# A change to a kernel

A Trainium2 kernel in Tile. Each change is traced through the code before it is run; then its result is given, and at the end why.

## The inputs

From the reference program:

~~~python
D_MODEL = 1024
BATCH = 1
SEQ = 1024
DEPTH = 2
N_A_LAYERS = DEPTH // 2
N_B_LAYERS = DEPTH - N_A_LAYERS
A_HEADS = 16
A_HEAD_DIM = D_MODEL // A_HEADS
A_QKV_WIDTH = 3 * A_HEADS * A_HEAD_DIM
Q_BLOCK = 128
B_GROUPS = ((128, 1), (512, 4), (2048, 16))
B_N_GROUPS = len(B_GROUPS)
B_HEADS_PER_GROUP = 8
B_HEAD_DIM = 64
B_WINDOW_STEPS = 128
B_Q_WIDTH = B_N_GROUPS * B_HEADS_PER_GROUP * B_HEAD_DIM
B_OUT_WIDTH = B_HEADS_PER_GROUP * B_HEAD_DIM
B_KV_WIDTH = 2 * B_Q_WIDTH
ALIBI_TOTAL_HEADS = B_N_GROUPS * B_HEADS_PER_GROUP
D_FF = 2816
CONV_WIDTH = 3
RMS_EPS = 1e-6
kernel_name = "yoco_fox_dilated_convffn_hybrid"
_drawn_inputs = setup_inputs
def setup_inputs(seed: int = 0) -> dict:
    key = jax.random.key(seed)
    ks = jax.random.split(key, 16)
    f32 = jnp.float32
    def nrm(k, shape, fan_in):
        return jax.random.normal(k, shape, f32) * (fan_in ** -0.5)
    def gain(k, shape):
        return 1.0 + 0.05 * jax.random.normal(k, shape, f32)
    return {
        "x": jax.random.normal(ks[0], (BATCH, SEQ, D_MODEL), f32),
        "a_w_in": nrm(ks[1], (N_A_LAYERS, D_MODEL, A_QKV_WIDTH + A_HEADS), D_MODEL),
        "a_b_f": 2.0 + 0.1 * jax.random.normal(ks[2], (N_A_LAYERS, A_HEADS), f32),
        "a_w_out": nrm(ks[3], (N_A_LAYERS, A_HEADS * A_HEAD_DIM, D_MODEL), A_HEADS * A_HEAD_DIM),
        "b_w_q": nrm(ks[4], (N_B_LAYERS, D_MODEL, B_Q_WIDTH), D_MODEL),
        "b_w_out": nrm(ks[5], (N_B_LAYERS, B_OUT_WIDTH, D_MODEL), B_OUT_WIDTH),
        "kv_norm_g": gain(ks[6], (D_MODEL,)),
        "w_kv": nrm(ks[7], (D_MODEL, B_KV_WIDTH), D_MODEL),
        "mix_norm_g": gain(ks[8], (DEPTH, D_MODEL)),
        "ffn_norm_g": gain(ks[9], (DEPTH, D_MODEL)),
        "ffn_w_up": nrm(ks[10], (DEPTH, D_MODEL, 2 * D_FF), D_MODEL),
        "ffn_conv_w": nrm(ks[11], (DEPTH, CONV_WIDTH, 2 * D_FF), CONV_WIDTH),
        "ffn_conv_b": 0.02 * jax.random.normal(ks[12], (DEPTH, 2 * D_FF), f32),
        "ffn_w_down": nrm(ks[13], (DEPTH, D_FF, D_MODEL), D_FF),
        "final_norm_g": gain(ks[14], (D_MODEL,)),
    }
def setup_inputs(seed=0):
    import zlib
    import numpy as np
    out = dict(_drawn_inputs(seed))
    spreads = {}
    factors = {'kv_norm_g': 3.212, 'ffn_conv_b': 2.865}
    for name, (base, spread) in spreads.items():
        noise = np.random.default_rng([zlib.crc32(name.encode()), seed]).standard_normal(out[name].shape)
        drawn = base * np.exp(spread * noise) if base else spread * noise
        out[name] = __import__('jax').numpy.asarray(drawn.astype(out[name].dtype))
    for name, factor in factors.items():
        out[name] = (out[name] * factor).astype(out[name].dtype)
    return out
~~~

## The kernel

This version passes the check below. Parts that the changes do not touch are left out, as marked.

~~~python
from contextlib import ExitStack, nullcontext
import concourse.bass as bass
import concourse.tile as tile
from concourse import mybir
from concourse.masks import make_identity
from concourse._compat import with_exitstack
F32 = mybir.dt.float32
F32R = mybir.dt.float32r
I32 = mybir.dt.int32
AF = mybir.ActivationFunctionType
ALU = mybir.AluOpType
PSUM = bass.MemoryType.PSUM
DRAM = bass.MemoryType.DRAM
P = 128
S = 1024
D = 1024
KD = D // P
KH = KD // 2
NB = S // P
H2 = 512
D_FF = 2816
NF = D_FF // P
EPS = 1e-6
BIG = 1.0e30
INIT = 3.0e38
A_HEADS = 16
DILS = (1, 4, 16)
NG = len(DILS)
HPG = 8
CHUNKS = (2,) * 9 + (4,)
RATIO_A = 1.0
RATIO_B = 1.5
def slope(g, h):
    return float(2.0 ** (-8.0 * (g * HPG + h + 1) / (NG * HPG)))
def half(hf):
    return slice(hf * H2, (hf + 1) * H2)
def halves(t):
    return t[:, half(0)], t[:, half(1)]
@with_exitstack
def trunk(ctx, tc, x, a_w_in, a_b_f, a_w_out, b_w_q, b_w_out, kv_norm_g, w_kv,
# ... lines 41 to 45 left out
    def pool(stack, name, bufs=1, **kw):
        return stack.enter_context(tc.tile_pool(name=name, bufs=bufs, reuse_waits="tile", **kw))
    const = pool(ctx, "const")
    dram = pool(ctx, "dram", space=DRAM)
    wp = pool(ctx, "wp")
    yp = pool(ctx, "yp")
    pmm = pool(ctx, "pmm", bufs=2, space=PSUM)
    ident = const.tile([P, P], F32, name="ident")
    make_identity(nc, ident)
    ones = const.tile([P, 1], F32, name="ones")
    nc.gpsimd.memset(ones, 1.0)
    x_sp = dram.tile([KD, P, S], F32, name="x_sp")
    o_sp = dram.tile([KD, 2, P, S], F32, name="o_sp")
    conv_sp = dram.tile([P, 4, 2 * NF], F32, name="conv_sp")
    aug = dram.tile([A_HEADS, 2, 4, S], F32, name="aug")
    yh = yp.tile([P, KD, S], F32R, name="yh")
    yl = yp.tile([P, KD, S], F32R, name="yl")
    def load_half(src, nk, cols, gain=None):
        raw, wh, wl = (wp.tile([P, H2], dt, name=n, bufs=b)[:, :nk * cols].rearrange(
            "p (k c) -> p k c", k=nk)
            for n, dt, b in (("wraw", F32, 3), ("wh", F32R, 6), ("wl", F32R, 6)))
        nc.sync.dma_start(raw, src)
        if gain is not None:
            nc.gpsimd.tensor_tensor(out=raw, in0=raw,
                                    in1=gain.unsqueeze(2).to_broadcast([P, nk, cols]),
                                    op=ALU.mult)
        nc.scalar.copy(wh, raw)
        nc.vector.tensor_tensor(out=wl, in0=raw, in1=wh.bitcast(F32), op=ALU.subtract)
        return [(wh[:, k], wl[:, k]) for k in range(nk)]
    def load_cols(w, c0, cols=P, gain=None):
        v = w.rearrange("(k p) c -> p k c", p=P)
        nk = v.shape[1]
        step = H2 // cols if cols >= P else nk
        res = []
        for k in range(0, nk, step):
            n = min(step, nk - k)
            res += load_half(v[:, k:k + n, c0:c0 + cols], n, cols,
                             None if gain is None else gain[:, k:k + n])
        return res
    def mm3(ps, terms):
        n = len(terms)
        for i, ((ah, al), (bh, bl)) in enumerate(terms):
            nc.tensor.matmul(ps, ah, bh, start=(i == 0), stop=False)
            nc.tensor.matmul(ps, ah, bl, start=False, stop=False)
            nc.tensor.matmul(ps, al, bh, start=False, stop=(i == n - 1))
            yield 3 * ps.shape[1]
    def project(ps, w, hf):
        sl = half(hf)
        yield from mm3(ps, [(w[k], (yh[:, k, sl], yl[:, k, sl])) for k in range(len(w))])
    def stream(tasks):
        w = None
        for i, (load, body) in enumerate(tasks):
            w = w or load()
            ahead = tasks[i + 1][0]() if i + 1 < len(tasks) else None
            yield from body(w)
            w = ahead
    def run(gen):
        for _ in gen:
            pass
    def weave(main, filler, ratio, ready=lambda: True):
        due = 0.0
        done = False
        for c in main:
            due = due + c * ratio if ready() else 0.0
            while due > 0 and not done:
                f = next(filler, None)
                done = f is None
                due -= f or 0
        while not done:
            done = next(filler, None) is None
    def split(h, l, src):
        nc.scalar.copy(h, src)
        return nc.vector.tensor_tensor(out=l, in0=src, in1=h.bitcast(F32), op=ALU.subtract).ins
    def rstd(r, ms, t):
        nc.scalar.activation(r, ms, AF.Sqrt)
        nc.vector.reciprocal(r, r)
        nc.vector.scalar_tensor_tensor(out=t, in0=r, scalar=-0.5, in1=r,
                                       op0=ALU.mult, op1=ALU.mult)
        nc.vector.tensor_tensor(out=t, in0=t, in1=ms, op=ALU.mult)
        nc.vector.scalar_tensor_tensor(out=r, in0=t, scalar=1.5, in1=r,
                                       op0=ALU.add, op1=ALU.mult)
    def mean_sq(ms, ss):
        nc.vector.tensor_scalar(out=ms, in0=ss, scalar1=1.0 / D, scalar2=EPS,
                                op0=ALU.mult, op1=ALU.add)
    def square_sums(fp, xT, hf, ds):
        acc, free = halves(fp.tile([P, S], F32, name="ca" if hf else "cg"))
        sq = [half_tile(fp) for _ in range(2)]
        for d in ds:
            nc.scalar.activation(sq[d % 2] if d else acc, xT[:, d, half(hf)], AF.Square)
            if d:
                nc.vector.tensor_tensor(out=acc, in0=acc, in1=sq[d % 2], op=ALU.add)
        return acc, free
    def token_rstd(fp, ps, xT, hf, sums=None):
        acc, free = sums or square_sums(fp, xT, hf, range(KD))
        for b in range(4):
            ins = nc.tensor.matmul(ps[:, b:b + 1], acc[:, b * P:(b + 1) * P], ones,
                                   start=True, stop=True)
        ms, r, t = (fp.tile([P, 4], F32, name=n, bufs=2) for n in ("nms", "nr", "nt"))
        mean_sq(ms, ps[:, 0:4])
        rstd(r, ms, t)
        return r, free, ins.ins
    def feature_rstd(fp, psum, xT, hf, sums=None):
        rt, r, first = token_rstd(fp, psum(), xT, hf, sums)
        ps = psum()
        for b in range(4):
            ins = nc.tensor.transpose(ps[:, b * P:(b + 1) * P],
                                      rt[:, b:b + 1].to_broadcast([P, P]), ident)
        nc.scalar.copy(r, ps)
        return r, (first, ins.ins)
    def gained(y, xT, gain, ds, sl):
        if gain is None:
            return [xT[:, d, sl] for d in ds]
        for i, d in enumerate(ds):
            nc.scalar.activation(y[i], xT[:, d, sl], AF.Identity, scale=gain[:, d:d + 1])
        return y
    def normed(y, xT, gain, d, sl, r):
        if gain is None:
            nc.vector.tensor_tensor(out=y, in0=xT[:, d, sl], in1=r, op=ALU.mult)
        else:
            nc.vector.scalar_tensor_tensor(out=y, in0=xT[:, d, sl], scalar=gain[:, d:d + 1],
                                           in1=r, op0=ALU.mult, op1=ALU.mult)
    def half_tile(fp):
        return fp.tile([P, H2], F32, name="u", bufs=4)
    def mid_tile(fp, name):
        return fp.tile([P, S], F32R, name=name, bufs=3)
    def norm_half(fp, psum, xT, gain, hf, raw):
        sl = half(hf)
        xg = gained(raw[KH:], xT, gain, range(KH, KD), sl)
        r, _ = feature_rstd(fp, psum, xT, hf)
        for k in range(KH):
            normed(raw[k], xT, gain, k, sl, r)
        for k in range(KH):
            nc.gpsimd.tensor_tensor(out=raw[KH + k], in0=xg[k], in1=r, op=ALU.mult)
        for d in range(KD):
            split(yh[:, d, sl], yl[:, d, sl], raw[d])
    def transposed_pv(ap, ptr, po, v, cells, groups):
        tp = ptr.tile([P, H2], F32, name="tp")
        pt = ap.tile([P, 2, H2], F32R, name="pt", bufs=3)
        flat = [c for g in groups for c in g[2]]
        runs = []
        for i, c in enumerate(flat):
            if c is not None:
                nc.tensor.transpose(tp[:, i * P:(i + 1) * P], c, ident)
            if runs and runs[-1][0] == (c is None):
                runs[-1][2] = (i + 1) * P
            else:
                runs.append([c is None, i * P, (i + 1) * P])
        for empty, a, b in runs:
            if empty:
                nc.gpsimd.memset(pt[:, :, a:b].bitcast(F32), 0.0)
            else:
                split(pt[:, 0, a:b], pt[:, 1, a:b], tp[:, a:b])
        for i, (kb, col, _) in enumerate(groups):
            for hl in range(2):
                first, last = cells
                nc.tensor.matmul(po[:, col:col + 2 * P], v(kb),
                                 pt[:, hl, i * 2 * P:(i + 1) * 2 * P],
                                 start=(first and i == 0 and hl == 0),
                                 stop=(last and i == len(groups) - 1 and hl == 1))
        yield 1000 * len(groups)
    def softmax(t, sc_cuts, masks, nm, l, rl):
        for ci, ((sc, a, b), m) in enumerate(zip(sc_cuts, masks)):
            nc.vector.tensor_tensor_reduce(
                out=t[:, a:b], in0=sc, in1=m, scale=1.0,
                scalar=INIT if ci == 0 else nm[ci - 1], op0=ALU.add, op1=ALU.min,
                accum_out=nm[ci])
        n = sc_cuts[-1][2]
        nc.scalar.activation(t[:, :n], t[:, :n], AF.Exp, bias=nm[len(sc_cuts) - 1],
                             scale=-1.0, accum_out=l)
        nc.vector.reciprocal(rl, l)
        nc.gpsimd.tensor_scalar(out=t[:, :n], in0=t[:, :n], scalar1=rl, scalar2=1.0,
                                op0=ALU.mult, op1=ALU.mult)
    def add_parts(dst, po, tmp, view=lambda t: t):
        nc.scalar.copy(tmp, po[64:P])
        nc.vector.tensor_tensor(out=dst, in0=view(po[0:64]), in1=view(tmp), op=ALU.add)
    w_in = a_w_in[0]
    def forget_gate(gp, w):
        z = gp.tile([A_HEADS, S], F32, name="z")
        e = gp.tile([A_HEADS, S], F32, name="e")
        one = gp.tile([A_HEADS, S], F32, name="one")
        nc.gpsimd.memset(one, 1.0)
        for hf in range(2):
            ps = pmm.tile([P, H2], F32, name="mm")
# ... lines 229 to 233 left out
        nc.vector.scalar_tensor_tensor(out=e, in0=z, scalar=0.0, in1=e,
                                       op0=ALU.min, op1=ALU.subtract)
        nc.vector.tensor_tensor_scan(out=z, data0=one, data1=e, initial=0.0,
                                     op0=ALU.mult, op1=ALU.add)
        ch = gp.tile([A_HEADS, S], F32R, name="ch")
        cl = gp.tile([A_HEADS, S], F32R, name="cl")
        split(ch, cl, z)
        nh = gp.tile([A_HEADS, S], F32, name="e")
        nl = gp.tile([A_HEADS, S], F32, name="z")
# ... lines 243 to 248 left out
    def head_tiles_a(hp, u):
        heads = []
        for j in range(2):
            t = [hp.tile([P, S], F32R, name=f"{n}{j}") for n in ("s1", "s2", "m1", "m2")]
            nc.sync.dma_start(t[1][64:68].bitcast(F32), aug[2 * u + j, 0])
            nc.sync.dma_start(t[3][64:68].bitcast(F32), aug[2 * u + j, 1])
            heads.append(t)
        return heads
    def project_q_a(heads, w):
        for hf in range(2):
            sl = half(hf)
            ps = pmm.tile([P, H2], F32, name="mm")
            yield from project(ps, w, hf)
            for j, (s1, s2, m1, m2) in enumerate(heads):
                pj = ps[64 * j:64 * j + 64]
                nc.scalar.activation(s1[0:64, sl], pj, AF.Copy, scale=-0.125)
                nc.vector.scalar_tensor_tensor(out=s1[64:P, sl], in0=pj, scalar=-0.125,
                                               in1=s1[0:64, sl].bitcast(F32),
                                               op0=ALU.mult, op1=ALU.subtract)
                nc.vector.tensor_copy(s2[0:64, sl], s1[0:64, sl])
    def project_k_a(heads, w):
        for hf in range(2):
            sl = half(hf)
            ps = pmm.tile([P, H2], F32, name="mm")
            yield from project(ps, w, hf)
            for j, (s1, s2, m1, m2) in enumerate(heads):
                pj = ps[64 * j:64 * j + 64]
                split(m1[0:64, sl], m2[0:64, sl], pj)
                nc.vector.tensor_copy(m1[64:P, sl], m1[0:64, sl])
    def project_v_a(vs, hf, w):
        for b in range(4):
            ps = pmm.tile([P, H2], F32, name="mm")
            sl = slice((4 * hf + b) * P, (4 * hf + b + 1) * P)
            yield from mm3(ps[:, :2 * P],
                           [((yh[:, k, sl], yl[:, k, sl]), w[k]) for k in range(KD)])
            for i in range(2):
                src = ps[:, i * P:(i + 1) * P].rearrange("p (j d) -> p j d", j=2)
                split(vs[i][:, b, :, 0:64], vs[i][:, b, :, 64:P], src)
    def scores_a(ap, psc, head, qg):
        s1, s2, m1, m2 = head
        probs = []
        for i in (2 * qg, 2 * qg + 1):
            n = (i + 1) * P
            qs = slice(i * P, n)
            if n > H2 or i == 2 * qg:
                t = ap.tile([P, S], F32, name="t", bufs=4)
            else:
                t = t[:, H2:]
            nm = ap.tile([P, 4], F32, name="nm", bufs=6)
# ... lines 298 to 300 left out
            for c0, c1 in cuts:
                sc = psc.tile([P, H2], F32, name="sc")
                w = max(c1 - c0, 2 * P)
                nc.tensor.matmul(sc[:, :w], s1[:, qs], m1[:, c0:c0 + w], start=True, stop=False)
                nc.tensor.matmul(sc[:, :w], s2[:68, qs], m2[:68, c0:c0 + w],
                                 start=False, stop=True)
                scs.append((sc[:, :c1 - c0], c0, c1))
                yield 2 * w
# ... lines 309 to 313 left out
    def attend_a(ap, ps_, u, heads, v, last):
        psc, ptr, pov = ps_
        def values(qg, j, probs, o):
            po = pov.tile([P, H2], F32, name="po")
# ... lines 318 to 326 left out
            tmp = ap.tile([P, 2 * P], F32, name="otmp", bufs=1)
# ... lines 328 to 330 left out
        waiting = None
        for qg in range(4):
            o = ap.tile([P, 2 * P], F32, name="o", bufs=2)
# ... lines 334 to 340 left out
    QW = NG * HPG * 64
    def by_residue(g, hf):
        d = DILS[g]
        n = S // d
        if d == 1:
            return (lambda t: t), (lambda t: t[:, half(hf)])
        return (lambda t: t.rearrange("p (t r) -> p r t", r=d),
                lambda t: t.rearrange("p (r t) -> p r t", r=d)[:, :, hf * (n // 2):
                                                               (hf + 1) * (n // 2)])
    def in_order(g, t, m):
        d = DILS[g]
        if d == 1:
            return t[:, half(m)]
        return t.rearrange("p (t r) -> p r t", r=d)[:, m * d // 2:(m + 1) * d // 2, :]
    def residues(g):
        d = DILS[g]
        return lambda t: t if d == 1 else t.rearrange("p (r t) -> p r t", r=d // 2)
    def project_v_b(vT, v, g, ptr, w, banks):
        for hf in range(2):
            src, dst = by_residue(g, hf)
            ps = banks(hf)
            yield from project(ps, w, hf)
            nc.scalar.copy(dst(vT), src(ps))
            yield 0
        for b4 in range(2):
            tp = ptr.tile([P, H2], F32, name="tp")
            for b in range(4):
                nc.tensor.transpose(tp[:, b * P:(b + 1) * P],
                                    vT[:, (4 * b4 + b) * P:(4 * b4 + b + 1) * P], ident)
            dst = v[:, 4 * b4:4 * b4 + 4]
            split(dst[:, :, :, 0:64], dst[:, :, :, 64:P],
                  tp.rearrange("p (b j d) -> p b j d", b=4, j=2))
    def project_q_b(heads, g, w, banks):
        for hf in range(2):
            src, dst = by_residue(g, hf)
            ps = banks(hf)
            yield from project(ps, w, hf)
            for j, (s1, m1, m2) in enumerate(heads):
                pj = src(ps[64 * j:64 * j + 64])
                nc.scalar.activation(dst(s1[0:64]), pj, AF.Copy, scale=-0.125)
                nc.vector.scalar_tensor_tensor(out=dst(s1[64:P]), in0=pj, scalar=-0.125,
                                               in1=dst(s1[0:64]).bitcast(F32),
                                               op0=ALU.mult, op1=ALU.subtract)
            yield 0
    def project_k_b(heads, g, w, banks):
        for hf in range(2):
            src, dst = by_residue(g, hf)
            ps = banks(hf)
            yield from project(ps, w, hf)
            for j, (s1, m1, m2) in enumerate(heads):
                split(dst(m1[0:64]), dst(m2[0:64]), src(ps[64 * j:64 * j + 64]))
            yield 0
        for s1, m1, m2 in heads:
            nc.vector.tensor_copy(m1[64:P], m1[0:64])
            nc.vector.tensor_copy(m2[64:P], m2[0:64])
    def scores_b(ap, psc, p, g, j, head, nm, ls, m):
        s1, m1, m2 = head
        bias = ap.tile([P, 2 * P], F32, name="bias", bufs=2)
        nc.gpsimd.tensor_scalar(out=bias[:, :P] if g == 2 else bias,
                                in0=dist2 if g == 2 else dist, scalar1=float(DILS[g]),
                                scalar2=slope(g, 2 * p + j), op0=ALU.mult, op1=ALU.mult)
        rl = ap.tile([P, 4], F32, name="rl", bufs=2)
        cell = {}
        for b in range(4 * m, 4 * m + 4):
# ... lines 405 to 407 left out
            sc = psc.tile([P, H2], F32, name="sc")
            qs = slice(b * P, (b + 1) * P)
            ks = slice(ws * P, (ws + 2) * P)
            nc.tensor.matmul(sc[:, :2 * P], s1[:, qs], m1[:, ks], start=True, stop=False)
            nc.tensor.matmul(sc[:, :2 * P], s1[:, qs], m2[:, ks], start=False, stop=True)
            c0 = (lo - ws) * P
            t = ap.tile([P, 2 * P], F32, name="t", bufs=8)
# ... lines 415 to 422 left out
    def attend_b(ap, ps_, p, g, heads, v, og, nm, ls, each_half):
        psc, ptr, pov = ps_
        def values(m, j, cell):
            js = slice(64 * j, 64 * j + 64)
            po = pov.tile([P, H2], F32, name="po")
# ... lines 428 to 434 left out
            for bi, bank in enumerate(banks):
                groups = [(kb, (q - f) * P, [cell.get((kb, q)), cell.get((kb, q + 1))])
                          for kb, q in bank]
                yield from transposed_pv(ap, ptr, po, lambda kb: v[:, kb, j],
                                         (bi == 0, bi == len(banks) - 1), groups)
            tmp = ap.tile([P, H2], F32, name="otmp", bufs=1)
# ... lines 441 to 443 left out
        waiting = None
# ... lines 445 to 451 left out
    def merge_b(ap, psc, ls, os, hf):
        sl = half(hf)
        lt = []
        for g in range(NG):
            tp = psc.tile([P, H2], F32, name="sc")
# ... lines 457 to 459 left out
            for i, b in enumerate(blocks):
                if i % 4 == 0:
                    lx = ap.tile([P, 4, 2, 64], F32, name="lx", bufs=2)
# ... lines 463 to 467 left out
                if g == 0:
                    nc.tensor.transpose(tp[:, i * P:(i + 1) * P], lb, ident)
                elif g == 1:
                    nc.tensor.transpose(tpr[:, i], lb, ident)
                else:
                    for r in range(2):
                        nc.tensor.matmul(tpr[:, 2 * b + r], lb,
                                         ident[:, 64 * r + 32 * hf:64 * r + 32 * hf + 32],
                                         start=True, stop=True)
            lt.append(tp)
        mx = ap.tile([P, 4, 2, 64], F32, name="lx", bufs=2).rearrange("p b j d -> p (b j d)")
        e = [ap.tile([P, H2], F32, name=f"e{g}") for g in range(NG)]
# ... lines 480 to 482 left out
        for g in range(NG):
            nc.vector.tensor_tensor(out=e[g], in0=lt[g], in1=mx, op=ALU.subtract)
            nc.scalar.activation(e[g], e[g], AF.Exp)
        nc.gpsimd.tensor_tensor(out=mx, in0=e[0], in1=e[1], op=ALU.add)
        nc.gpsimd.tensor_tensor(out=mx, in0=mx, in1=e[2], op=ALU.add)
        for i in range(4):
            c = slice(i * P, (i + 1) * P)
            nc.vector.reciprocal(mx[:, c], mx[:, c])
        for g in range(NG):
            eng = nc.gpsimd if g == 0 else nc.vector
            eng.tensor_tensor(out=e[g], in0=os[g][:, sl], in1=e[g], op=ALU.mult)
        nc.vector.tensor_tensor(out=e[1], in0=e[1], in1=e[2], op=ALU.add)
        nc.vector.tensor_tensor(out=e[0], in0=e[0], in1=e[1], op=ALU.add)
        nc.vector.tensor_tensor(out=e[0], in0=e[0], in1=mx, op=ALU.mult)
        return e[0]
    placed = []
    def emit_o(ap, k, c, o, last):
        sl = slice(c * 2 * P, (c + 1) * 2 * P)
        if last:
            split(yh[:, k, sl], yl[:, k, sl], o)
            placed.append((k, c))
            return
        parts = [ap.tile([P, 2 * P], F32R, name=n) for n in ("oh", "ol")]
        split(*parts, o)
        for i, t in enumerate(parts):
            nc.sync.dma_start(o_sp[k, i][:, sl], t.bitcast(F32))
    def reload(xT, n):
        for hf in range(2):
            sl = half(hf)
            for k in range(n):
                nc.sync.dma_start(yh[:, k, sl].bitcast(F32), o_sp[k, 0][:, sl])
                nc.sync.dma_start(yl[:, k, sl].bitcast(F32), o_sp[k, 1][:, sl])
            for d in range(KD):
                nc.sync.dma_start(xT[:, d, sl], x_sp[d][:, sl])
    def blocks_done(gen):
        d = 0
        for n in gen:
            if n == 0:
                yield d
                d += 1
    def out_proj(w_out, hf, xT):
        def body(d, w):
            ps = pmm.tile([P, H2], F32, name="mm")
            yield from project(ps, w, hf)
            nc.vector.tensor_tensor(out=xT[:, d, half(hf)], in0=ps, in1=xT[:, d, half(hf)],
                                    op=ALU.add)
            yield 0
        return stream([(lambda d=d: load_cols(w_out, d * P), lambda w, d=d: body(d, w))
                       for d in range(KD)])
    def sides(y3):
        lo, hi, t0, t1 = slice(0, KH), slice(KH, KD), half(0), half(1)
        res = {n: (yh[:, k, t], yl[:, k, t])
               for n, k, t in (("B11", lo, t0), ("T1", lo, t1), ("B21", hi, t0), ("B22", hi, t1))}
        for n in ("T2", "T3", "T4"):
            res[n] = tuple(y3.tile([P, KH, H2], F32R, name=n + p) for p in "hl")
        return res
    def first_half(fp, psum, xT, gain, B, raw):
        norm_half(fp, psum, xT, gain, 0, raw)
        for k in range(KH):
            nc.gpsimd.tensor_tensor(out=raw[KH + k], in0=raw[KH + k], in1=raw[k],
                                    op=ALU.subtract)
            for n, src in (("T2", raw[k]), ("T4", raw[KH + k])):
                nc.sync.dma_start(B[n][1][:, k].bitcast(F32), src)
    def second_half(fp, psum, xT, gain, B, raw, sums):
        sl = half(1)
        b11, diff = (B[n][1].bitcast(F32) for n in ("T2", "T4"))
        b12, b22 = raw[:KH], gained(raw[KH:], xT, gain, range(KH, KD), sl)
        r, steps = feature_rstd(fp, psum, xT, 1, sums)
        def part(n, k, src):
            return split(B[n][0][:, k], B[n][1][:, k], src)
        for k in range(KH):
            normed(b12[k], xT, gain, k, sl, r)
        for k in range(KH):
            t1 = half_tile(fp)
            nc.vector.tensor_tensor(out=t1, in0=b12[k], in1=b11[:, k], op=ALU.subtract)
            part("T1", k, t1)
        t3 = b12
        for k in range(KH):
            with tc.issue_after(done) if k else nullcontext():
                nc.gpsimd.tensor_tensor(out=b22[k], in0=b22[k], in1=r, op=ALU.mult)
            done = nc.gpsimd.tensor_tensor(out=t3[k], in0=b22[k], in1=b12[k],
                                           op=ALU.subtract).ins
        for k in range(KH):
            t2 = half_tile(fp)
            nc.vector.tensor_tensor(out=t2, in0=t3[k], in1=b11[:, k], op=ALU.add)
            last = part("T2", k, t2)
        with tc.issue_after(last):
            for k in range(KH):
                part("T3", k, t3[k])
        with tc.issue_after(done):
            for k in range(KH):
                t4 = half_tile(fp)
                nc.gpsimd.tensor_tensor(out=t4, in0=diff[:, k], in1=t3[k], op=ALU.subtract)
                with tc.issue_after(last):
                    part("T4", k, t4)
        with tc.issue_after(last):
            for k in range(KH):
                part("B22", k, b22[k])
        return steps
    LOAD, PREP, SPLIT = 6, 5, 3
    def ffn(l, xT, fp, psu, y3, B, norm):
        cw = conv[l]
        wu = ffn_w_up[l].rearrange("(k p) c -> p k c", p=P)
        wd = ffn_w_down[l].rearrange("(f p) d -> p f d", p=P)
        mids = {}
        def blocks(t):
            return t.rearrange("p (k c) -> p k c", c=P)
        def tap(c, fb, hf):
            u = half_tile(fp)
            a = hf * H2
            nc.scalar.activation(u, c[:, half(hf)], AF.Identity, bias=cw[:, 3, fb:fb + 1],
                                 scale=cw[:, 2, fb:fb + 1])
            for i in (1, 2):
                t = max(a, i)
                nc.vector.scalar_tensor_tensor(out=u[:, t - a:], in0=c[:, t - i:a + H2 - i],
                                               scalar=cw[:, 2 - i, fb:fb + 1], in1=u[:, t - a:],
                                               op0=ALU.mult, op1=ALU.add)
            return u
        def hl():
            return [wp.tile([P, H2], F32R, name=n, bufs=6) for n in ("wh", "wl")]
        def up(f):
            raw, w, t, ps = {}, {}, {}, {}
            pairs = {}
            def load(*names):
                for n in names:
                    block, half_ = n[1], int(n[2]) - 1
                    if f != 1:
                        raw[n] = (wp.tile([P, H2], F32, name="wraw", bufs=3) if block == "1" else
                                  fp.tile([P, H2], F32, name="fraw", bufs=2))
                    else:
                        if block not in pairs:
                            pairs[block] = mid_tile(fp, "mh" if block == "1" else "ml")
                        raw[n] = halves(pairs[block].bitcast(F32))[half_]
                    fb = f if block == "1" else NF + f
                    nc.sync.dma_start(blocks(raw[n]), wu[:, half_ * KH:half_ * KH + KH,
                                                         fb * P:(fb + 1) * P])
            def prep(n):
                w[n] = hl()
                a, b, op = {"S1": ("A21", "A22", ALU.add), "S2": ("S1", "A11", ALU.subtract),
                            "S3": ("A11", "A21", ALU.subtract)}.get(n, (None,) * 3)
                if a:
                    raw[n] = fp.tile([P, H2], F32, name="sraw", bufs=2)
                    nc.gpsimd.tensor_tensor(out=raw[n], in0=raw[a], in1=raw[b], op=op)
                if n == "S2":
                    nc.gpsimd.tensor_tensor(out=raw["A12"], in0=raw["A12"], in1=raw["S2"],
                                            op=ALU.subtract)
                    raw["S4"] = raw["A12"]
            def part(n):
                split(*w[n], raw[n])
            def product(n, bn, bank, start):
                if start:
                    ps[bank] = psu.tile([P, H2], F32, name="up")
                (ah, al), (bh, bl) = w[n], B[bn]
                for k in range(KH):
                    c = slice(k * P, (k + 1) * P)
                    for i, (a, b) in enumerate(((ah, bh), (ah, bl), (al, bh))):
                        nc.tensor.matmul(ps[bank], a[:, c], b[:, k],
                                         start=(start and k == 0 and i == 0),
                                         stop=(k == KH - 1 and i == 2),
                                         skip_group_check=True)
            def tile_of(n):
                if n not in t:
                    t[n] = fp.tile([P, S], F32, name=n)
                return halves(t[n])
            def snap(n, hf, bank):
                nc.scalar.copy(tile_of(n)[hf], ps[bank])
            def add(n, hf, bank, n1, hf1):
                nc.vector.tensor_tensor(out=tile_of(n)[hf], in0=ps[bank], in1=tile_of(n1)[hf1],
                                        op=ALU.add)
            def gate(hf):
                t["gate", hf] = u = tap(t["cg"], NF + f, hf)
                nc.scalar.activation(u, u, AF.Silu)
            def middle(hf):
                if f not in mids:
                    if f < NF - 1:
                        mids[f] = [mid_tile(fp, n) for n in ("mh", "ml")]
                    else:
                        m = y3.tile([P, KH, H2], F32R, name="T2h").rearrange("p k t -> p (k t)")
                        mids[f] = [m[:, :S], m[:, S:]]
                u = tap(t["ca"], f, hf)
                nc.vector.tensor_tensor(out=u, in0=u, in1=t["gate", hf], op=ALU.mult)
                split(*(m[:, half(hf)] for m in mids[f]), u)
            def c11():
                snap("cg", 0, "X")
                add("ca", 0, "Q", "cg", 0)
            none = lambda: None
            return [
                (lambda: load("A11"), "A11",
                 lambda: product("A11", "B11", "X", True)),
                (lambda: load("A12"), "A12",
                 lambda: (product("A12", "B21", "Q", True), f != 1 and c11())),
                (lambda: load("A21", "A22"), "S1",
                 lambda: (product("S1", "T1", "Z", True), f == 1 and c11())),
                (none, "S2",
                 lambda: (product("S2", "T2", "X", False), snap("ca", 1, "X"))),
                (none, "S3",
                 lambda: (product("S3", "T3", "X", False), snap("cg", 1, "X"),
                          add("cg", 1, "Z", "cg", 1))),
                (none, "A22",
                 lambda: (product("A22", "T4", "X", False), snap("cg", 0, "X"),
                          gate(0), middle(0), gate(1))),
                (none, "S4",
                 lambda: (product("S4", "B22", "Z", False), add("ca", 1, "Z", "ca", 1),
                          middle(1))),
            ], prep, part
        def up_steps(f):
            steps, prep, part = up(f)
            return [(ld, lambda n=n: prep(n), lambda n=n: part(n), use) for ld, n, use in steps]
        def down_step(f0, nf, c0, hfs):
            cols = H2 // nf
            w = []
            def prep():
                w.extend(hl())
                w.append(wp.tile([P, H2], F32, name="wraw", bufs=3))
                nc.sync.dma_start(w[2].rearrange("p (f d) -> p f d", f=nf),
                                  wd[:, f0:f0 + nf, c0:c0 + cols])
            def use():
                for d in range(c0 // P, (c0 + cols) // P):
                    for hf in hfs:
                        sl = half(hf)
                        ps = (pmm.tile([P, H2], F32, name="mm") if len(hfs) > 1 else
                              psu.tile([P, H2], F32, name="up"))
                        terms = []
                        for i in range(nf):
                            c = slice(i * cols + d * P - c0, i * cols + d * P - c0 + P)
                            mh, ml = mids[f0 + i]
                            terms.append(((w[0][:, c], w[1][:, c]), (mh[:, sl], ml[:, sl])))
                        run(mm3(ps, terms))
                        nc.vector.tensor_tensor(out=xT[:, d, sl], in0=ps, in1=xT[:, d, sl],
                                                op=ALU.add)
            return lambda: None, prep, lambda: split(*w), use
        first = [up_steps(f) for f in range(2)]
        steps = [first[f][i] for i0, i1 in ((0, 2), (2, 4), (4, 7)) for f in range(2)
                 for i in range(i0, i1)]
        done = 2
        f0 = 0
        for nf in CHUNKS:
            ahead = f0 + nf + 1 if f0 + nf + CHUNKS[-1] < NF else NF if f0 + nf == NF else f0 + nf + 1
            while done < min(ahead, NF):
                steps += up_steps(done)
                done += 1
            if f0 + nf < NF:
                steps += [down_step(f0, nf, c, (0, 1)) for c in range(0, D, H2 // nf)]
            else:
                for hf in range(2):
                    steps += [down_step(f0, nf, c, (hf,)) for c in range(0, D, H2 // nf)]
            f0 += nf
        n = len(steps)
        for i in range(-LOAD, n):
            if i == 0:
                first, second = norm()
            if 0 <= i + SPLIT < n:
                steps[i + SPLIT][2]()
            if 0 <= i + PREP < n:
                steps[i + PREP][1]()
            if i + LOAD < n:
                steps[i + LOAD][0]()
            if 1 <= i <= 3:
                with tc.issue_after(first if i == 1 else second):
                    steps[i][3]()
            elif i >= 0:
                steps[i][3]()
            if i in (n - 1 - D * CHUNKS[-1] // H2, n - 1):
                yield int(i == n - 1)
    def finish(fp, psum, y3, xT, hf):
        rt, _, _ = token_rstd(fp, psum(), xT, hf)
        if hf == 0:
            finish.gain = g = y3.tile([P, KH, H2], F32R, name="T4h").bitcast(F32) \
                .rearrange("p k t -> p (k t)")[:, :D]
            nc.sync.dma_start(g, final_norm_g.rearrange("(o d) -> o d", o=1).to_broadcast([P, D]))
        for b in range(4):
            tb = 4 * hf + b
            xn = y3.tile([P, KH, H2], F32R, name=("T3h", "T3l")[b % 2]).bitcast(F32) \
                .rearrange("p k t -> p (k t)")[:, :D]
            for h2 in range(2):
                tp = psum()
                for k in range(4):
                    nc.tensor.transpose(tp[:, k * P:(k + 1) * P],
                                        xT[:, 4 * h2 + k, tb * P:(tb + 1) * P], ident)
                nc.vector.scalar_tensor_tensor(out=xn[:, half(h2)], in0=tp, scalar=rt[:, b:b + 1],
                                               in1=finish.gain[:, half(h2)],
                                               op0=ALU.mult, op1=ALU.mult)
            nc.sync.dma_start(out[tb * P:(tb + 1) * P, :], xn)
    conv = [None, None]
    right = ExitStack()
    with ExitStack() as st:
        psc = pool(st, "psc", bufs=3, space=PSUM)
        ptr = pool(st, "ptr", bufs=2, space=PSUM)
        pov = pool(st, "pov", space=PSUM)
        ps_ = (psc, ptr, pov)
        hp_r = pool(right, "heads_ar", side="right")
        vp = pool(st, "va")
        NP = A_HEADS // 2
        heads, vals = {}, {}
        def tasks_a(u):
            def q(w):
                heads[u] = head_tiles_a(hp_l if u % 2 else hp_r, u)
                yield from project_q_a(heads[u], w)
            def v(uu, hf, w):
                vals[uu, hf] = [vp.tile([P, 4, 2, P], F32R, name="v", bufs=6) for _ in range(2)]
                yield from project_v_a(vals[uu, hf], hf, w)
            def lv(uu):
                return load_cols(w_in, 2 * D + uu * 2 * P, cols=2 * P)
            def end(w):
                yield None
            ts = [(lambda: load_cols(w_in, u * P), q),
                  (lambda: load_cols(w_in, D + u * P), lambda w: project_k_a(heads[u], w))]
            if u == 0:
                ts += [(lambda: lv(0), lambda w, hf=hf: v(0, hf, w)) for hf in range(2)]
            elif u < NP - 1:
                uu, hf = (u + 1) // 2, (u + 1) % 2
                ts.append((lambda: lv(uu), lambda w: v(uu, hf, w)))
            return ts + [(lambda: True, end)]
        with ExitStack() as s0:
            p0 = pool(s0, "first")
            xins = []
            g0 = p0.tile([P, D], F32, name="g0")
            for tb in range(NB):
                xin = p0.tile([P, D], F32, name="xin", bufs=NB)
# ... lines 802 to 805 left out
                y = p0.tile([P, D], F32, name="y", bufs=2)
                sm = p0.tile([P, 4], F32, name="sm", bufs=2)
# ... lines 808 to 813 left out
                for hd in range(2):
                    tp = psc.tile([P, H2], F32, name="sc")
# ... lines 816 to 820 left out
                    split(yh[sl], yl[sl], tp.rearrange("p (k t) -> p k t", k=4))
            gp = pool(s0, "gate")
            b_f = gp.tile([A_HEADS, 1], F32, name="b_f")
            nc.sync.dma_start(b_f, a_b_f.rearrange("o h -> h o"))
# ... lines 825 to 829 left out
            for tb, xin in enumerate(xins):
                for hd in range(2):
                    tp = ptr.tile([P, H2], F32, name="tp")
# ... lines 833 to 836 left out
                    xo = p0.tile([P, 4, P], F32, name="xo", bufs=2)
# ... lines 838 to 840 left out
            rows = gp.tile([40, P], F32, name="rows")
# ... lines 842 to 844 left out
            gains = const.tile([P, 40], F32, name="gains")
            tp = ptr.tile([P, H2], F32, name="tp")
# ... lines 847 to 851 left out
            for l in range(2):
                crow = gp.tile([2 * NF, 4, P], F32, name="crow")
# ... lines 854 to 856 left out
                taps = const.tile([P, 4, 2 * NF], F32, name="conv") if l == 0 else \
                    gp.tile([P, 4, 2 * NF], F32, name="conv")
                conv[l] = taps if l == 0 else conv_sp
                tp = ptr.tile([P, H2], F32, name="tp")
# ... lines 861 to 867 left out
        causal = ap.tile([P, H2], F32, name="causal")
        nc.gpsimd.memset(causal, 0.0)
        nc.gpsimd.affine_select(out=causal, in_=causal, compare_op=ALU.is_ge, fill=BIG,
                                base=H2 - P, pattern=[[-1, H2]], channel_multiplier=1)
        for u in range(NP):
            if u == NP - 1:
                right.close()
                xT = pool(right, "xA", side="right").tile([P, KD, S], F32, name="xT")
# ... lines 876 to 880 left out
    def after_mixer(st, l, w_out, xT):
        fp = pool(st, f"ffn{l}")
        y3 = pool(st, f"y3{l}")
        B = sides(y3)
        psu = pool(st, f"psu{l}", bufs=6, space=PSUM)
        def mm():
            return pmm.tile([P, H2], F32, name="mm")
        raw = [h for _ in range(2) for n in ("mh", "ml")
               for h in halves(mid_tile(fp, n).bitcast(F32))]
        first_half(fp, lambda: psu.tile([P, H2], F32, name="up"), xT, g_ffn[l], B, raw)
        sums = square_sums(fp, xT, 1, blocks_done(out_proj(w_out, 1, xT)))
        for hf in ffn(l, xT, fp, psu, y3, B,
                      lambda: second_half(fp, mm, xT, g_ffn[l], B, raw, sums)):
            yield hf, fp, mm, y3
    with ExitStack() as st:
        for hf, fp, mm, y3 in after_mixer(st, 0, a_w_out[0], xT):
            for d in range(KD):
                nc.sync.dma_start(x_sp[d][:, half(hf)], xT[:, d, half(hf)])
            raws = [y3.tile([P, KH, H2], F32R, name=("T3", "T4")[hf] + p).bitcast(F32)
                    for p in "hl"]
            raw = [t[:, k] for t in raws for k in range(KH)]
            norm_half(fp, mm, xT, None, hf, raw)
    taps = const.tile([P, 4, 2 * NF], F32, name="conv")
    nc.sync.dma_start(taps, conv[1])
    conv[1] = taps
    with ExitStack() as st:
# ... lines 907 to 915 left out
        dist_i = ap.tile([P, 2 * P], F32, name="bias", bufs=2).bitcast(I32)
        nc.gpsimd.iota(dist_i, pattern=[[-1, 2 * P]], base=P, channel_multiplier=1)
        dist = ap.tile([P, 2 * P], F32, name="dist")
        nc.gpsimd.tensor_copy(dist, dist_i)
        nc.gpsimd.affine_select(out=dist, in_=dist, compare_op=ALU.is_ge, fill=BIG,
                                base=P, pattern=[[-1, 2 * P]], channel_multiplier=1)
        nc.gpsimd.affine_select(out=dist, in_=dist, compare_op=ALU.is_ge, fill=BIG,
                                base=0, pattern=[[1, 2 * P]], channel_multiplier=-1)
        dist2 = ap.tile([P, P], F32, name="dist2")
        nc.gpsimd.tensor_copy(dist2, dist[:, P:])
        nc.gpsimd.memset(dist2[64:P, 0:64], BIG)
        units = [(p, g) for p in range(HPG // 2) for g in (2, 1, 0)]
        heads, vals = {}, {}
        def tasks_b(i):
            p, g = units[i]
            base = (g * HPG + 2 * p) * 64
            def banks(n):
                def bank(hf):
                    if i == 0 and n + hf in (1, 2):
                        return psc.tile([P, H2], F32, name="sc")
                    return pmm.tile([P, H2], F32, name="mm")
                return bank
            def v(w):
                vT = vtp.tile([P, S], F32, name="vT")
                vals[i] = ap.tile([P, NB, 2, P], F32R, name="v", bufs=2)
                yield from project_v_b(vT, vals[i], g, ptr, w, banks(0))
            def q(w):
                hp = hp_l if i % 2 else hp_r
                heads[i] = [[hp.tile([P, S], F32R, name=f"{n}{j}") for n in ("s1", "m1", "m2")]
                            for j in range(2)]
                yield from project_q_b(heads[i], g, w, banks(1))
            def k(w):
                yield from project_k_b(heads[i], g, w, banks(2))
            def by_halves(ws):
                parts = [f(w) for f, w in zip((v, q, k), ws)]
                for part in parts:
                    for c in part:
                        yield c
                        if c == 0:
                            break
                for part in parts:
                    yield from part
            def end(w):
                yield None
# ... lines 960 to 962 left out
            if i == 0:
                return [(lambda: [ld() for ld in loads], by_halves), (lambda: True, end)]
            return list(zip(loads, (v, q, k))) + [(lambda: True, end)]
        filler = stream([t for i in range(len(units)) for t in tasks_b(i)])
        while next(filler) is not None:
            pass
        for i, (p, g) in enumerate(units):
            last = i == len(units) - 1
            if g == 2:
                nm, ls = (ap.tile([P, NG, 2, NB], F32, name=n, bufs=2) for n in ("nm", "ls"))
                ogs = [ap.tile([P, S], F32, name=f"og{q}", bufs=1 + (q == 2)) for q in range(NG)]
            def lse(sl):
                nc.scalar.activation(ls[sl], ls[sl], AF.Ln)
                nc.vector.tensor_tensor(out=ls[sl], in0=ls[sl], in1=nm[sl], op=ALU.subtract)
            def out_half(m):
                o = merge_b(ap, psc, ls, ogs, m)
                for c in range(2):
                    emit_o(ap, p, 2 * m + c, o[:, c * 2 * P:(c + 1) * 2 * P], last)
            def each_half(m):
                if g == 0 and last:
                    if m == 0:
                        lse((slice(None), slice(1, NG)))
                    lse((slice(None), 0, slice(None), slice(4 * m, 4 * m + 4)))
                    out_half(m)
                elif g == 0 and m == 1:
                    lse((slice(None),))
                    for hf in range(2):
                        out_half(hf)
            if last:
                right.close()
                xT = pool(right, "xB", side="right").tile([P, KD, S], F32, name="xT")
# ... lines 994 to 999 left out
        for hf, fp, mm, y3 in after_mixer(st, 1, b_w_out[0], xT):
            finish(fp, mm, y3, xT, hf)
    right.close()
_INS = ["x", "a_w_in", "a_b_f", "a_w_out", "b_w_q", "b_w_out", "kv_norm_g", "w_kv",
        "mix_norm_g", "ffn_norm_g", "ffn_w_up", "ffn_conv_w", "ffn_conv_b", "ffn_w_down",
        "final_norm_g"]
_OUTS = [((1, 1024, 1024), "float32")]
def kernel(**inputs):
    import numpy as _np
    import concourse.bacc as _bacc
    from concourse.bass_utils import run_bass_kernel_spmd as _run
    nc = _bacc.Bacc("TRN2", target_bir_lowering=False, num_devices=1,
                    dynamic_dma_scratch_size=256)
    arrays, args = {}, []
    for name in _INS:
        a = _np.ascontiguousarray(inputs[name])
        arrays[f"in_{name}_dram"] = a
        args.append(nc.dram_tensor(f"in_{name}_dram", a.shape, mybir.dt.from_np(a.dtype),
                                   kind="ExternalInput").ap())
    for i, (shape, dtype) in enumerate(_OUTS):
        dt = mybir.dt.from_np(_np.dtype(dtype))
        args.append(nc.dram_tensor(f"out_{i}_dram", shape, dt, kind="ExternalOutput").ap())
    with tile.TileContext(nc, schedule_with_timeline_sim=True) as tc:
        trunk(tc, *args)
    r = _run(nc, [arrays], core_ids=[0])
    return r.results[0]["out_0_dram"]
~~~

## The check

Each version is built for the chip and then run in the instruction-level simulator with its race detector on. The run must end, and the outputs must be finite and agree with the reference within bounds. A version can fail by a data race, a semaphore race, a deadlock, NaN or inf, wrong values, a read of memory that it has not written, or a refusal by the build. The simulator fills memory that was never written with NaN and refuses most reads of bytes that still belong to an earlier tile. Tile gives a tile its slot at its first write; tiles of one tag take their slots in the order in which the code first writes them, while other ready work may be reordered; a deadlock over slots is found when the kernel is built.

## Change 1, to the kernel above

~~~diff
--- before.py
+++ after.py
@@ -616,17 +616,18 @@
                     fb = f if block == "1" else NF + f
                     nc.sync.dma_start(blocks(raw[n]), wu[:, half_ * KH:half_ * KH + KH,
                                                          fb * P:(fb + 1) * P])
+            def combine(n, a, b, op):
+                raw[n] = raw[a] if n == "S4" else fp.tile([P, H2], F32, name="sraw", bufs=2)
+                nc.gpsimd.tensor_tensor(out=raw[n], in0=raw[a], in1=raw[b], op=op)
             def prep(n):
                 w[n] = hl()
-                a, b, op = {"S1": ("A21", "A22", ALU.add), "S2": ("S1", "A11", ALU.subtract),
-                            "S3": ("A11", "A21", ALU.subtract)}.get(n, (None,) * 3)
-                if a:
-                    raw[n] = fp.tile([P, H2], F32, name="sraw", bufs=2)
-                    nc.gpsimd.tensor_tensor(out=raw[n], in0=raw[a], in1=raw[b], op=op)
-                if n == "S2":
-                    nc.gpsimd.tensor_tensor(out=raw["A12"], in0=raw["A12"], in1=raw["S2"],
-                                            op=ALU.subtract)
-                    raw["S4"] = raw["A12"]
+                if n == "S1":
+                    combine("S1", "A21", "A22", ALU.add)
+                elif n == "S4":
+                    combine("S2", "S1", "A11", ALU.subtract)
+                    combine("S4", "A12", "S2", ALU.subtract)
+                elif n == "S3":
+                    combine("S3", "A11", "A21", ALU.subtract)
             def part(n):
                 split(*w[n], raw[n])
             def product(n, bn, bank, start):
@@ -672,18 +673,16 @@
                 (lambda: load("A12"), "A12",
                  lambda: (product("A12", "B21", "Q", True), f != 1 and c11())),
                 (lambda: load("A21", "A22"), "S1",
-                 lambda: (product("S1", "T1", "Z", True), f == 1 and c11())),
+                 lambda: (product("S1", "T1", "Z", True), f != 1 and snap("cg", 1, "Z"))),
+                (none, "S4",
+                 lambda: (f == 1 and (c11(), snap("cg", 1, "Z")), product("S4", "B22", "Z", False), snap("ca", 1, "Z"))),
                 (none, "S2",
-                 lambda: (product("S2", "T2", "X", False), snap("ca", 1, "X"))),
+                 lambda: (product("S2", "T2", "X", False), add("ca", 1, "X", "ca", 1))),
                 (none, "S3",
-                 lambda: (product("S3", "T3", "X", False), snap("cg", 1, "X"),
-                          add("cg", 1, "Z", "cg", 1))),
+                 lambda: (product("S3", "T3", "X", False), add("cg", 1, "X", "cg", 1))),
                 (none, "A22",
                  lambda: (product("A22", "T4", "X", False), snap("cg", 0, "X"),
-                          gate(0), middle(0), gate(1))),
-                (none, "S4",
-                 lambda: (product("S4", "B22", "Z", False), add("ca", 1, "Z", "ca", 1),
-                          middle(1))),
+                          gate(0), middle(0), gate(1), middle(1))),
             ], prep, part
         def up_steps(f):
             steps, prep, part = up(f)
@@ -712,7 +711,7 @@
                                                 op=ALU.add)
             return lambda: None, prep, lambda: split(*w), use
         first = [up_steps(f) for f in range(2)]
-        steps = [first[f][i] for i0, i1 in ((0, 2), (2, 4), (4, 7)) for f in range(2)
+        steps = [first[f][i] for i0, i1 in ((0, 2), (2, 3), (3, 7)) for f in range(2)
                  for i in range(i0, i1)]
         done = 2
         f0 = 0
~~~

### Trace

1. Diff inventory.
- `combine` and `prep`: S2 and S4 are now both formed in the prep of step "S4". They touch tag `sraw` (bufs=2), and S4 still overwrites `raw["A12"]`.
- Step list: S4 moves from last to index 3, followed by S2 (4), S3 (5) and A22 (6). Banks X, Q and Z and tiles `ca` and `cg` are affected.
- `snap("cg", 1, "Z")` is new, `snap("ca", 1, "Z")` replaces the X snapshot, and the adds now take X.
- For f=1, `c11()` moves from S1's use to S4's use.
- `middle(1)` joins the A22 step.
- The interleaving of f=0 and f=1 becomes (0,2), (2,3), (3,7) instead of (0,2), (2,4), (4,7).

2. Algebra. Before, with X = A11·B11 and Z = S1·T1, ca1 = X + S2·T2 + Z + S4·B22, and cg1 = X + S2·T2 + S3·T3 + Z. After, cg1 is first Z (S1·T1 alone), then Z gains S4·B22 and goes to ca1. X gains S2·T2 and is added to ca1, then gains S3·T3 and is added to cg1. The final sums are the same. cg0 is still X after the A22 product, and ca0 = Q + X comes from `c11`. For f=1 the tuple evaluates `c11(), snap("cg", 1, "Z")` before `product("S4", ...)`, so the snapshots precede the new accumulation. The algebra holds.

3. PSUM. Can the early S4 product clear something? `product("S4", "B22", "Z", False)` passes start=False, and Z was opened by `product("S1", "T1", "Z", True)`. X, Q and Z of f=0 and f=1 fill six `up` banks in the order X0, Q0, X1, Q1, Z0, Z1. X2, at position 14, comes after the last read of X0, `snap("cg", 0, "X")` at position 9. X1 is last read at position 13, and f=2's S1 is at 16. No clear hits a live group.

4. New positions in `steps`: f0.A11=0, f0.A12=1, f1.A11=2, f1.A12=3, f0.S1=4, f1.S1=5, f0.S4=6, f0.S2=7, f0.S3=8, f0.A22=9, f1.S4=10, f1.S2=11, f1.S3=12, f1.A22=13, and f2 starts at 14. A step at position j runs its part at i=j-3, its prep at i=j-5 and its load at i=j-6, in that order inside one i.

5. Does S4 overwrite `raw["A12"]` before A12 is split? For a later f, at relative positions, part(A12) is at 1-3=-2 and prep(S4) is at 3-5=-2. The part block stands first in the iteration, so the split reads A12 before the overwrite. For f=0, part is at -2 and prep at 1; for f=1, 0 and 5. Order is tight but kept.

6. `fraw` (bufs=2), for consecutive later f: A22 is now split at 6-3=3, and the next f loads A21/A22 at 9-6=3. Part precedes load, so the slot's last reader is already in the code. A21's last reader, the S3 combine, is at 5-5=0. No inversion here.

7. `sraw` (bufs=2), later f. S1 is allocated at -3, S2 at -2 and S3 at 0. S3 takes S1's slot; S1's readers are the S2 combine at -2 and part(S1) at 2-3=-1, both earlier. The next f's S1, at 4, takes S2's slot, and part(S2) is at 4-3=1. This steady pattern works.

8. `sraw` for the interleaved pair. The prep order is now:
- i=-1 (position 4): `combine("S1", ...)` for f=0, the first sraw tile, slot 0.
- i=0 (position 5): `combine("S1", ...)` for f=1, the second tile, slot 1. Its prep is the same as for f=0, on other raw loads; `fp.tile([P, H2], F32, name="sraw", bufs=2)` serves both.
- i=1 (position 6): `combine("S2", "S1", "A11", ALU.subtract)` for f=0, a third tile.

The third tile needs a slot at its first write, which is this gpsimd `tensor_tensor`. Which slot can be free? Slot 0 holds S1 of f=0, and this same instruction reads it as `in0=raw[a]` with a="S1". Its release depends on all accessors, this one included. Slot 1 holds S1 of f=1, whose reader `combine("S2", "S1", ...)` comes in the prep of position 10, at i=5, and itself writes a later sraw tile.

9. Can reordering rescue it? Tiles of one tag are first written in code order: S1(0), S1(1), S2(0), S3(0) (position 8, i=3), S2(1) (position 10, i=5), S3(1). S2(1) cannot precede S2(0), so S1(1) stays held; S1(0) stays held because S2(0) has to read it. Both releases depend on S2(0) having been written. The in-place case is not available either: only S4 takes `raw[a]`, while S2 makes a fresh tile. The wait is a cycle on every schedule.

10. Did the old order avoid this? Its positions were f0.S1=4, f0.S2=5, f1.S1=6, f1.S2=7, giving sraw S1(0), S2(0), S1(1), S2(1). S2(0) took the second slot while S1(0) was still live. S1(1) then took slot 0, whose readers were the S2(0) combine at i=0 and part(S1) at i=1; the prep of position 6 is at i=1, after the part. So the (2,4) grouping kept each S1 next to its S2, and the (2,3) grouping separates them.

11. Remaining places. The `cg`/`ca` tiles of f=1 are now first written at position 10, after f=0's `middle(1)` at 9. B22 is split inside `second_half`, emitted at i=0, before its first use at position 6. For f=21 the new `T2h` tile is first written in `middle(0)` at relative step 6, after the S2 product at 4. `u` uses four buffers in the A22 step: two gates and two middles. `wh`/`wl` are written in step order, with six slots against a distance of three. The issue_after window 1 to 3 covers the same steps. None of these fails.

12. Weighing. The data flow and the PSUM use hold. The one fault is slot exhaustion on `sraw`: with two live S1 tiles in two slots, f=0's S2 needs a third slot to be written, and it is itself a reader that must finish before slot 0 frees. This does not depend on timing or on an omitted line. Capacity is not the issue, so it is not a refusal for space; the scheduler should find no possible progress while building. The forecast is a deadlock over slots.

Verdict before the run: it deadlocks (chance of passing: 3 in 100).

### Result

The version deadlocked.

~~~text
DeadlockException: Deadlock detected!
Tile conv_13218 (needed by I-13219, InstDMACopy from kernel.py::903) is waiting for a slot of tag 'conv' (without tag= or offset=, a tile's tag is its name) of pool 'const' (bufs=1); all of that tag's slots are held by conv_997.
Tile fraw_8009 (needed by I-8010, InstDMACopy from kernel.py::617) is waiting for a slot of tag 'fraw' (without tag= or offset=, a tile's tag is its name) of pool 'ffn0' (bufs=2); all of that tag's slots are held by fraw_7675, fraw_7677.
Tile sraw_7811 (needed by I-7812, InstTensorTensor from kernel.py::621) is waiting for a slot of tag 'sraw' (without tag= or offset=, a tile's tag is its name) of pool 'ffn0' (bufs=2); all of that tag's slots are held by sraw_7683, sraw_7792.
Tile wraw_7964 (needed by I-7965, InstDMACopy from kernel.py::617) is waiting for a slot of tag 'wraw' (without tag= or offset=, a tile's tag is its name) of pool 'wp' (bufs=3); all of that tag's slots are held by wraw_7656, wraw_7660, wraw_7945.
Tile cg_8013 (needed by I-8014, InstTensorCopy from kernel.py::649) is waiting for a slot of tag 'cg' (without tag= or offset=, a tile's tag is its name) of pool 'ffn0' (bufs=1); all of that tag's slots are held by cg_7827.
If the tiles on a line above must be live at the same time, raise bufs= for their tag or give some of them another tag.
  line 1021, in kernel: with tile.TileContext(nc, schedule_with_timeline_sim=True) as tc:
~~~

## Trying a fix

Step 8 found it: sraw_7811, for I-7812, is S2 of f=0; sraw_7683 and sraw_7792 are the two S1 tiles. The interleave line set it off. Step 10's old grouping would put f=1's S2 before the S2 split of f=0, so (2, 7) is used.

~~~diff
--- before.py
+++ after.py
@@ -712,5 +712,5 @@
             return lambda: None, prep, lambda: split(*w), use
         first = [up_steps(f) for f in range(2)]
-        steps = [first[f][i] for i0, i1 in ((0, 2), (2, 3), (3, 7)) for f in range(2)
+        steps = [first[f][i] for i0, i1 in ((0, 2), (2, 7)) for f in range(2)
                  for i in range(i0, i1)]
         done = 2
~~~

Tag sraw now runs S1, S2, S3 of f=0, then of f=1. Each third write follows its slot's last split: S3 at i=2 after 1, S1 of f=1 at 4 after 3, S2 at 5 after 4. No space is added. f=1's c11 stays at position 10, after f=0's A22 at 8. The remaining risk is a hidden fault in the earlier S4 or in an omitted line; it looks small. Chance of passing: 90 in 100.

The patched version passed the check.

The pass bears out that the `(2, 3), (3, 7)` grouping caused the deadlock; the patched version was not run on a chip. The patch cures the fault: each S2 is again written before the next f's S1. It gives up f=1's S1 between f=0's S1 and S4, while S4 stays early.

## Why change 1 failed

A tile waits while all its tag's slots are held; the message states this. A slot frees only after its tile's last use. So, while all slots are held, at least one of them must have a last use that can run before the first write that waits; a use that is that write, depends on it, or makes a later first write of the same tag cannot. Before the change, `(2, 4)` kept S2 of f=0 ahead of S1 of f=1.

The trace in hindsight. The forecast was right. Steps 8 and 9 decided it, and step 10 correctly names the `(2, 4)` grouping as the earlier protection. The result settles the slot question on `sraw`. The doubts closed in steps 2, 3, 5, 6 and 11 on algebra, banks, `fraw` and `T2h` are not tested by the failing build, since no program came out. The patched version keeps the new preps and uses, so its pass supports step 2 and the steady `sraw` pattern of step 7. It moves S4, S2, S3 and A22 of f=0 and S1 of f=1, so the positions of these in steps 4 and 8 are not those that ran.

To carry over. When a change reorders interleaved steps that share a small tag, list that tag's first writes in the new code order and check, at each one, that some slot's last use can run before it. A last use that stands later in the code is no fault by itself, since ready work may be reordered; it is one where it needs this write or a later first write of the tag.
